# A change to a kernel

A Trainium2 kernel in raw Bass. Each change is traced through the code before it is run; then its result is given, and at the end why.

## The inputs

From the reference program:

~~~python
D_MODEL = 1024
BATCH = 1
SEQ = 1024
DEPTH = 2
GRID_W = 64
CTX_LEN = 256
ATT_HEADS = 8
ATT_KV_HEADS = 2
ATT_HEAD_DIM = 64
ATT_WIDTH = ATT_HEADS * ATT_HEAD_DIM
KV_WIDTH = ATT_KV_HEADS * ATT_HEAD_DIM
WINDOW = 128
BLOCK = 128
ROPE_BASE = 10000.0
M_HEADS = 4
M_HEAD_DIM = 128
M_WIDTH = M_HEADS * M_HEAD_DIM
CONV_K = 5
CHUNK = 128
N_DIR = 2
MIX_WIDTH = ATT_WIDTH + M_WIDTH
EPS = 1e-6
SPLIT_SIZES = (ATT_WIDTH, KV_WIDTH, KV_WIDTH, ATT_WIDTH, M_WIDTH, M_WIDTH, M_WIDTH, M_WIDTH, M_WIDTH, N_DIR * M_HEADS, N_DIR * M_HEADS)
IN_COLS = 2 * ATT_WIDTH + 2 * KV_WIDTH + 5 * M_WIDTH + 2 * N_DIR * M_HEADS
DEPTH_2 = 1
MIX_WIDTH_2 = D_MODEL
N_MIXERS = 4
GROUP_WIDTH = MIX_WIDTH_2 // N_MIXERS
ATT_HEADS_2 = 4
ATT_VDIM = GROUP_WIDTH // ATT_HEADS_2
ATT_QK = ATT_VDIM // 2
Q_BLOCK = 128
CONV_WIDTH = 31
CONV_GROUPS = 4
FNET_GROUPS = 4
SGU_CHUNK = 128
SGU_GROUPS = 4
D_FF = 4 * D_MODEL
A_COLS = 3 * GROUP_WIDTH
B_COLS = 2 * GROUP_WIDTH
C_COLS = GROUP_WIDTH
def setup_inputs(seed=0):
    out = dict(first_inputs(seed))
    for name, value in second_inputs(seed + 1).items():
        if name != "x":
            out[name + "_2"] = value
    return out
def setup_inputs(seed=0):
    import zlib
    import numpy as np
    out = dict(_drawn_inputs(seed))
    spreads = {}
    factors = {'norm_g': 4.315, 'conv_b': 24.695, 'sink': 8.0, 'head_g': 5.747}
    for name, (base, spread) in spreads.items():
        noise = np.random.default_rng([zlib.crc32(name.encode()), seed]).standard_normal(out[name].shape)
        drawn = base * np.exp(spread * noise) if base else spread * noise
        out[name] = __import__('jax').numpy.asarray(drawn.astype(out[name].dtype))
    for name, factor in factors.items():
        out[name] = (out[name] * factor).astype(out[name].dtype)
    return out
~~~

## The kernel

This version passes the check below. Parts that the changes do not touch are left out, as marked.

~~~python
from contextlib import ExitStack
import numpy as np
import concourse.bass as bass
from concourse import mybir
F32 = mybir.dt.float32
BF16 = mybir.dt.bfloat16
F16 = mybir.dt.float16
F32R = mybir.dt.float32r
ACT = mybir.ActivationFunctionType
ALU = mybir.AluOpType
AX_X = mybir.AxisListType.X
P = 128
D_MODEL = 1024
KT = D_MODEL // P
SEQ, CTX = 1024, 256
NX, NC = SEQ // P, CTX // P
NTOK = SEQ + CTX
NTILE = NX + NC
DEPTH = 2
HEADS, KV, DH = 8, 2, 64
MH, MD = 4, 128
MW = MH * MD
# ... lines 23 to 38 left out
SMALL = 3264
# ... lines 40 to 42 left out
        self.sem, self.base, self.n = sem, 0, 0
# ... lines 44 to 49 left out
def host_constants():
# ... lines 51 to 99 left out
    high, low = np.repeat([1, 1, 0, 0], 32), np.repeat([0, 0, 1, 1], 32)
    rows, four = np.arange(P)[:, None, None], np.arange(4)[None, :, None]
# ... lines 102 to 104 left out
    high, low = np.repeat([1, 0, 1, 0], 32), np.repeat([0, 1, 0, 1], 32)
    out["rep"] = np.concatenate([rep_q, np.stack([copy * high, copy * low], 1).astype(f)[:, None]], 1)
    return out
def pairs(eng, n, body):
    for t in range(2):
        body(t, t)
    with eng.Fori(1, n) as i:
        for u in range(2):
            body(2 * i + u, u)
def host_layout(inputs):
    f = np.float32
    def rows(w):
        return w.reshape(w.shape[0] // P, P, w.shape[1]).transpose(1, 0, 2)
# ... lines 118 to 120 left out
    def spread(v):
        return np.broadcast_to(v[None], (P,) + v.shape)
    i = {k: np.asarray(v) for k, v in inputs.items()}
    o = dict(host_constants())
# ... lines 125 to 132 stand in the diff
    for d in range(2):
# ... lines 134 to 140 left out
    for w in i["w_in"]:
        aq, ak, av, az, mq, mk, mv, mo, mz, mi, mf, _ = np.split(w, cut, 1)
# ... lines 143 to 145 left out
        w_ft.append(np.stack([rows(m) for m in [ak] + q + sum([np.split(m, 4, 1) for m in (az, mq, mk)], [])]))
# ... lines 147 to 150 left out
    two = {k[:-2]: v[0] for k, v in i.items() if k.endswith("_2") and k != "final_g_2"}
# ... lines 152 to 168 left out
        at = DH * (g % 2)
# ... lines 170 to 175 left out
def build(nc, A, out):
    with ExitStack() as ctx:
        def sb(name, shape, dt=F32):
            return ctx.enter_context(nc.sbuf_tensor(f"{name}_sb", shape, dt))
        ident = sb("ident", [P, P])
        rot = sb("rot", [P, P])
        small = sb("small", [P, SMALL])
# ... lines 183 to 186 left out
        scc = sb("scc", [P, KT, 2])
        mod = sb("mod", [P, 2, 2 * KT])
        norm_g = sb("norm_g", [P, DEPTH, KT])
        mod_scale = sb("mod_scale", [P, 2, KT])
        pick = small[:, 1024 + 3 * NTILE * 36:][:, 0:2 * P].rearrange("p (v m) -> p v m", v=2)
        gate_rows = small[:, 0:D_MODEL]
# ... lines 193 to 211 left out
        ARENA = 47700
        arena = sb("arena", [P, ARENA])
        arena_at = nc.sbuf_base - 4 * ARENA
        XH, XL, V_TM, TW, TS = 0, 10240, 20480, 22016, 38400
        QT, KR, CST, ROWS, TRIG, ROPE, ACC = 26112, 31232, 33920, 36504, 39064, 41112, 42904
# ... lines 217 to 222 left out
        def part(at, *shape):
            n = int(np.prod(shape))
            assert at + n <= ARENA, (at, shape)
            return shaped(arena[:, at:at + n], shape)
# ... lines 227 to 230 left out
        def apart(name, at, *shape):
            n = int(np.prod(shape))
            assert at + n <= ARENA, (at, shape)
            return shaped(nc.alloc_sbuf_tensor_at(f"{name}_sb", [P, n], F32, offset=arena_at + 4 * at)[:, :], shape)
# ... lines 235 to 250 stand in the diff
        q_t = part(QT, 4, NTILE, P)
# ... lines 252 to 290 left out
        gate, gate_c, final_g = part(ACC, D_MODEL), part(ACC + 1024, D_MODEL), part(ACC + 1024, D_MODEL)
        sq_junk = part(ROWS, D_MODEL)
        sq_last = part(ROWS + 1024, D_MODEL)
        ps = ctx.enter_context(nc.psum_tensor("ps", [P, 8, 512], F32))
# ... lines 295 to 376 left out
        x_dram = [A["xall"]] + [dram(f"x_{l + 1}", [NTILE, P, D_MODEL]) for l in range(DEPTH)]
        def layer_tiles(l):
            return NTILE if l < DEPTH - 1 else NX
        def first_block_layer(l, block, sems):
            def sem(name):
                sems.append(nc.alloc_semaphore(name=f"{name}_{l}"))
                return sems[-1]
# ... lines 384 to 387 left out
            const_ld = sem("const_ld")
            CONSTS = [(ident[:, :], "ident"), (rot[:, :], "rot"), (sel[:, :, :], "sel"), (tri[:, :, :], "tri"),
                      (cc[:, :, :], "cc"), (pick[64:66, :, :], "pick"), (norm_g[:, :, :], "norm_g"),
                      (conv_w[:, :, :, :], "conv_w"), (conv_b[:, :, :], "conv_b"), (gate_b[:, :, :], "gate_b"),
# ... lines 392 to 405 stand in the diff
            pads = sem_per_layer("pads")
# ... lines 407 to 432 left out
            p_w, p_fg = sem_per_layer("p_w"), sem_per_layer("p_fg")
# ... lines 434 to 440 stand in the diff
                    body(b, b, WIN, WIN)
                with eng.Fori(1, NX // 2 - 1) as i:
# ... lines 443 to 448 left out
            def tm_products():
                made = []
# ... lines 451 to 454 left out
            def tm_evacuated(i):
                of = tm_products()
# ... lines 457 to 459 left out
            def mlstm_steps(step, ctx_outputs):
                for j in range(NTILE):
                    tiles = (NX + j, NTILE - 1 - j) if j < NC else (j - NC, NX - 1 - (j - NC))
                    after = None if j == NTILE - 1 else NX + j + 1 if j < NC - 1 else j + 1 - NC
                    step(j, tiles, ctx_outputs or j >= NC, after, ctx_outputs or j >= NC - 1)
            @block.sync
            def _(sp):
# ... lines 467 to 484 stand in the diff
                    def store(i, b, t):
                        evacuated, n = tm_evacuated(i)
                        to, width = targets[b](t)
                        sp.wait_ge(evacuated, n)
# ... lines 489 to 500 stand in the diff
                                sp.dma_start(ft_raw[n % 2], A["w_ft"][l, n - 1]).then_inc(ft_w[l][n % 2], 16)
                        if i >= 3:
                            store(i - 3, *made[i - 3])
                    for i in range(TM_ALL - 3, TM_ALL):
                        store(i, *made[i])
                def ft(l):
                    sp.wait_ge(nt_tr, NTILE)
                    sp.dma_start(cos_t, A["cos"]).then_inc(ft_trig[l], 16)
                    sp.dma_start(sin_t, A["sin"]).then_inc(ft_trig[l], 16)
# ... lines 510 to 531 left out
                def mlstm(l):
# ... lines 533 to 537 left out
                    def step(j, tiles, outputs, next_tile, next_outputs):
# ... lines 539 to 544 left out
                        if j == 1:
                            sp.wait_ge(a_out[l], nt)
                            sp.dma_start(w_out, A["w_out"][l]).then_inc(p_w[l], 16)
                    mlstm_steps(step, nt > NX)
                def output(l):
                    nt = layer_tiles(l)
                    if l == DEPTH - 1:
                        sp.dma_start(final_g, A["final_g"]).then_inc(p_fg[l], 16)
                    sp.wait_ge(m_h[l], 2 * nt)
                    sp.wait_ge(m_del[l], 2 * NTILE)
                    sp.wait_ge(m_w[l], 2 * nt)
# ... lines 556 to 562 stand in the diff
                        sp.dma_start(x_dram[l + 1][t], x_new[u]).then_inc(p_store[l][u], 16)
                    def next_loads(t, u):
                        sp.wait_ge(p_hz[l], t + 1)
# ... lines 566 to 584 stand in the diff
                norm_tm(l)
                ft(l)
                attention(l)
                mlstm(l)
# ... lines 589 to 610 stand in the diff
                                           start=True, stop=True)
                    mm.then_inc(gt_mm, 1)
                def norm_tm(l):
                    def turn(t):
                        u = t % 2
                        pe.wait_ge(nt_xs, t + 1)
                        if t >= 2:
                            pe.wait_ge(nt_ev_act, t - 1)
                            pe.wait_ge(nt_ev_dve, t - 1)
                        for k in range(KT):
                            mm = pe.transpose(ps[:, 2 * u + k // 4, (k % 4) * P:(k % 4 + 1) * P],
                                              xt[t % 3][:, k * P:(k + 1) * P], ident[:, :])
# ... lines 623 to 629 stand in the diff
                            pe.wait_ge(*tm_evacuated(i - 4))
                        for k in range(KT):
                            at, hi, lo = ps[:, 4 + i % 4, 0:TM_WIDTH[b]], xn_hi[:, k, t, :], xn_lo[:, k, t, :]
                            pe.matmul(at, hi, tm_hi[b][:, k, :], start=k == 0, stop=False)
# ... lines 634 to 648 stand in the diff
                        pe.wait_ge(*tm_evacuated(i))
                    pe.wait_ge(nt_ev_act, NTILE)
                    pe.wait_ge(nt_ev_dve, NTILE)
# ... lines 652 to 655 left out
                    def tile(n, ntok):
# ... lines 657 to 660 left out
                        for c, at in enumerate(range(0, ntok, 512)):
                            size = min(512, ntok - at)
                            for k in range(KT):
                                to, hi, lo = ps[:, 3 * u + c, 0:size], ft_hi[u][:, k, :], ft_lo[u][:, k, :]
# ... lines 665 to 836 left out
                def output(l):
                    nt = layer_tiles(l)
                    def turn(t, u):
                        pe.wait_ge(p_hz[l], t + 1)
                        if not isinstance(t, int) or t >= 2:
                            pe.wait_ge(p_ev[l], t - 1)
                        for j in range(MH):
                            mm = pe.transpose(ps[:, 4 + u, j * P:(j + 1) * P], h_z[u][:, j * P:(j + 1) * P], ident[:, :])
                        mm.then_inc(p_tr[l], 1)
# ... lines 846 to 856 left out
                    def product(t, u):
                        pe.wait_ge(p_ev[l], t + 1)
                        pe.wait_ge(p_att[l], t - 1)
                        pe.wait_ge(p_gated[l], t - 1)
                        for c in range(2):
                            for k in range(KT):
# ... lines 863 to 868 stand in the diff
                    pe.wait_ge(m_h[l], 2 * nt)
                    pe.wait_ge(m_c[l], 2 * NTILE)
                    turn(0, 0)
                    turn(1, 1)
# ... lines 873 to 888 stand in the diff
# ... lines 889 to 892 left out
            def _(dve):
                def bcast(col, n):
                    return col.unsqueeze(2).to_broadcast([col.shape[0], col.shape[1], n])
                def setup():
# ... lines 897 to 899 left out
# ... lines 900 to 905 stand in the diff
                    dve.tensor_scalar(stat[:, 1, c:c + 1], stat[:, 0, c:c + 1], 1.0 / D_MODEL, EPS, ALU.mult, ALU.add).then_inc(nt_ms, 1)
                    dve.wait_ge(nt_rs, t + 1)
                    dve.tensor_scalar(xt[t % 3], xt[t % 3], stat[:, 2, c:c + 1], None, ALU.mult).then_inc(nt_xs, 1)
# ... lines 909 to 931 stand in the diff
                    dve.wait_ge(gt_mm, 1)
                    dve.wait_ge(mqk_out[0], 16 * MH)
                    for v in range(n_v):
# ... lines 935 to 952 stand in the diff
                            dve.wait_ge(tm_out[i % 4], 16 * (i // 4))
                        got = ps[:, 4 + i % 4, :]
                        if b == 1:
                            ins = dve.tensor_copy(tm_st[i % 4], got)
                        else:
                            dve.tensor_copy(tm_st[i % 4][:, 0:MD], got[:, 0:MD])
# ... lines 959 to 982 stand in the diff
# ... lines 983 to 987 left out
                def low_ft(n):
                    u = n % 2
                    dve.wait_ge(ft_w_hi, n)
                    dve.tensor_tensor(ft_lo[u], ft_raw[u], ft_hi[u].bitcast(F32), ALU.subtract).then_inc(ft_w_lo, 1)
# ... lines 992 to 1147 left out
                    def rows(g):
                        return slice(g * DH, (g + 1) * DH)
# ... lines 1150 to 1240 left out
                def output(l):
                    nt = layer_tiles(l)
                    def heads_norm(t, u):
# ... lines 1244 to 1253 left out
                    def residual(t, u, gate):
# ... lines 1255 to 1262 left out
                        dve.tensor_tensor(x_new[u], gated, x_in[u], ALU.add).then_inc(p_new[l], 1)
                        if l == DEPTH - 1:
                            dve.wait_ge(f_sq, t + 1)
                            dve.tensor_scalar(stat[:, 1, 4:5], stat[:, 0, 4:5], 1.0 / D_MODEL, EPS, ALU.mult, ALU.add).then_inc(f_ms, 1)
                            dve.wait_ge(f_rs, t + 1)
                            dve.scalar_tensor_tensor(out=x_new[u], in0=x_new[u], scalar=stat[:, 2, 4:5], in1=final_g,
                                                     op0=ALU.mult, op1=ALU.mult).then_inc(f_x, 1)
                    if l == DEPTH - 1:
# ... lines 1271 to 1287 stand in the diff
                mlstm(l)
                output(l)
            @block.scalar
            def _(act):
                def modulation():
                    if l == 0:
                        act.wait_ge(const_ld, CONST_ALL)
                        act.activation(scc[:, :, :], cc[:, :, :], ACT.Silu).then_inc(silu_c, 1)
                def high_tm(b):
                    act.wait_ge(tm_w[b], 16)
                    act.activation(tm_hi[b], tm_raw[b], ACT.Copy).then_inc(tm_w_hi, 1)
                def high_ft(n):
                    u = n % 2
                    act.wait_ge(ft_w[l][u], 16 * ((n + 1) // 2))
                    act.activation(ft_hi[u], ft_raw[u], ACT.Copy).then_inc(ft_w_hi, 1)
                def norm_tm(l):
                    def squares(t):
                        act.wait_ge(nt_ld[t % 3], 16 * (t // 3) + 16)
# ... lines 1306 to 1324 stand in the diff
                            act.wait_ge(tm_out[i % 4], 16 * (i // 4))
                        if b == 0:
                            ins = act.activation(tm_st[i % 4], ps[:, 4 + i % 4, :], ACT.Silu)
# ... lines 1328 to 1348 stand in the diff
                            evacuate(i, b)
# ... lines 1350 to 1631 left out
            def sem(name):
                sems.append(nc.alloc_semaphore(name=f"{name}_{number}"))
                return sems[-1]
# ... lines 1635 to 1666 left out
            xn_hi, xn_lo = sem("xn_hi"), sem("xn_lo")
# ... lines 1668 to 1684 left out
                def load_x(t, u):
                    if not isinstance(t, int) or t >= 2:
                        sp.wait_ge(x_ld[u], 8 * (t - u) if not isinstance(t, int) else 16 * (t // 2))
                    sp.dma_start(x_res[:, t, :], x_dram[DEPTH][t]).then_inc(x_ld[u], 16)
# ... lines 1689 to 1715 left out
                def next_loads(g, u):
                    sp.wait_ge(up_mm, FT * g)
                    load_up(g + 1, 1 - u)
                    sp.wait_ge(dn_mm, 16 * g)
                    load_down(g)
# ... lines 1721 to 1736 left out
                def store(t, u):
                    sp.wait_ge(out_ready, t + 1)
                    sp.dma_start(out[t], out_s[u]).then_inc(out_st[u], 16)
# ... lines 1740 to 2019 left out
                def scale_rows(n, xs, t, u):
                    s = norm_sems[n]
                    mean_square(n, t)
                    dve.wait_ge(s["rs"], t + 1)
                    if not isinstance(t, int) or t >= 2:
                        dve.wait_ge(s["tr"], t - 1)
                    dve.tensor_scalar(xs[u], x_res[:, t, :], stat[:, 2, bass.ds(t, 1)], None, ALU.mult).then_inc(s["xs"], 1)
# ... lines 2027 to 2134 left out
                    def residual(t, u):
                        dve.wait_ge(wo_mm, t + 1)
                        dve.tensor_tensor(x_res[:, t, :], x_res[:, t, :], ps_flat[:, 2048 + 1024 * u:3072 + 1024 * u], ALU.add).then_inc(x_add, 1)
# ... lines 2138 to 2225 left out
                def high(t):
                    s = norm_sems["2"]
                    act.wait_ge(s["ev_act"], t + 1)
                    act.wait_ge(s["ev_dve"], t + 1)
                    for n in range(2):
                        ins = act.activation(xn2_hi[n][:, :, bass.ts(t, P)], xn2_raw[:, 4 * n:4 * n + 4, bass.ts(t, P)], ACT.Copy)
                    ins.then_inc(xn_hi, 1)
# ... lines 2233 to 2296 left out
                    def evacuate(s, h):
                        act.wait_ge(d_t, s + 1)
                        act.activation(w_t[h % 2].rearrange("p n q -> p (n q)"), ps_flat[:, 2048:3072], ACT.Copy).then_inc(d_t_act, 1)
# ... lines 2300 to 2427 left out
                    def low(t):
                        pool.wait_ge(xn_hi, t + 1)
                        for n in range(2):
                            cols = bass.ts(t, P)
                            ins = pool.tensor_tensor(xn2_lo[n][:, :, cols], xn2_raw[:, 4 * n:4 * n + 4, cols], xn2_hi[n][:, :, cols].bitcast(F32),
                                                     ALU.subtract)
                        ins.then_inc(xn_lo, 1)
# ... lines 2435 to 2493 left out
~~~

## The check

Each version is built for the chip and then run in the instruction-level simulator with its race detector on. The run must end, and the outputs must be finite and agree with the reference within bounds. A version can fail by a data race, a semaphore race, a deadlock, NaN or inf, wrong values, a read of memory that it has not written, or a refusal by the build. The simulator fills memory that was never written with NaN and refuses most reads of bytes that still belong to an earlier tile.

## Change 1, to the kernel above

~~~diff
--- before.py
+++ after.py
@@ -125,8 +125,12 @@
     o["wmask"] = (o["wmask"].view(np.uint32) >> 16).astype(np.uint16)
     o["xall"] = np.concatenate([i["x"][0], i["ctx"][0]], 0).reshape(NTILE, P, D_MODEL)
     o["cc"] = np.stack([cols(i["c"][0]), cols(i["c_ctx"])], 2)
-    o["w_ada"] = np.stack([np.stack([rows(w[:, 512 * b:512 * b + 512]) for b in range(6)]) for w in i["w_ada"]])
-    o["b_ada"] = np.broadcast_to(i["b_ada"][None], (2,) + i["b_ada"].shape)
+    o["w_ada"] = i["w_ada"].reshape(DEPTH, KT, P, 3 * D_MODEL)
+    b_ada = np.zeros((DEPTH, P, 2, 512), f)
+    for n in range(6):
+        for v in range(2):
+            b_ada[:, 32 * (n % 4) + v, n // 4] = i["b_ada"][:, 512 * n:512 * (n + 1)]
+    o["b_ada"] = b_ada
     o["norm_g"], o["conv_b"], o["head_g"] = cols(i["norm_g"]), cols(i["conv_b"]), cols(i["head_g"])
     o["conv_w"] = cols(i["conv_w"]).transpose(0, 1, 3, 2)
     gate = np.zeros((36, DEPTH, 2), f)
@@ -235,16 +239,19 @@
         xn_hi, xn_lo = rounded("xn1_hi", XH, KT, NTILE, P), rounded("xn1_lo", XL, KT, NTILE, P)
         xn_hi_flat, xn_lo_flat = [x.rearrange("p k t n -> p k (t n)") for x in (xn_hi, xn_lo)]
         v_tm = part(V_TM, NTILE + 2, P)
-        ada_w = [part(XH + 4096 * u, KT, 512) for u in range(2)]
-        ada_b, mod_rows = arena[0:2, XL:XL + 3 * D_MODEL], arena[0:2, XL + 3 * D_MODEL:XL + 5 * D_MODEL]
+        ada_first = ([part(XL + 2048 * u, 2 * D_MODEL) for u in range(4)], [part(TW + at, D_MODEL) for at in (3072, 7168)],
+                     part(XL + 8192, 2, 512), part(XL + 9216, 512))
+        ada_late = [part(ROWS + 2048 + 2048 * u, 2 * D_MODEL) for u in range(2)]
+        ada_next = (ada_late, [w[:, 0:D_MODEL] for w in ada_late], part(ACC + 2048, 2, 512), part(ACC + 3072, 512))
         tm_raw = [part(TW + 8192 * (b % 2), KT, n) for b, n in enumerate(TM_WIDTH)]
         tm_lo = [rounded(f"tm_lo{b}", TW + 8192 * (b % 2), KT, n) for b, n in enumerate(TM_WIDTH)]
         tm_hi = [rounded(f"tm_hi{b}", TW + 8192 * (b % 2) + 4096, KT, n) for b, n in enumerate(TM_WIDTH)]
         xt = [part(TS + 1024 * u, D_MODEL) for u in range(3)]
-        xf = [apart(f"xf{u}", TS + 3072 + 1024 * u, KT, P) for u in range(2)]
+        xm = [apart(f"xm{u}", TS + 3072 + 2048 * u, KT, 2 * P) for u in range(2)]
+        x_hat = part(XH, KT, NTILE, P)
         gates_tm = part(TS + 3072, NTILE, 4, 32)
-        junk = part(TS + 5120, D_MODEL)
-        tm_st = [part(TS + 6144 + 512 * u, MW) for u in range(4)]
+        junk = part(V_TM, D_MODEL)
+        tm_st = [part(TS + 7168 + 512 * u, MW) for u in range(4)]
         ft_raw = [part(TW + 2048 * u, KT, P) for u in range(2)]
         ft_lo = [rounded(f"ft_lo{u}", TW + 2048 * u, KT, P) for u in range(2)]
         ft_hi = [rounded(f"ft_hi{u}", TW + 2048 * u + 1024, KT, P) for u in range(2)]
@@ -392,14 +399,17 @@
                       (head_g[:, :, :], "head_g"), (sink[:, :, :], "sink")]
             CONST_ALL = 16 * len(CONSTS)
             setup_dve = sem("setup_dve")
-            ada_ld, ada_use = [sem(f"ada_ld{u}") for u in range(2)], sem("ada_use")
-            silu_c, ada_b_ld, ada_row = sem("silu_c"), sem("ada_b_ld"), sem("ada_row")
-            mod_tr, mod_col, ada_done = sem("mod_tr"), sem("mod_col"), sem("ada_done")
+            silu_c = sem("silu_c")
+            def ada_sems(when, bufs):
+                made = {n: sem(f"ada_{n}_{when}") for n in ("use", "b_ld", "row", "tr", "mod")}
+                return {**made, "ld": [sem(f"ada_ld{u}_{when}") for u in range(bufs)]}
+            ada_own = ada_sems("own", 4) if l == 0 else None
+            ada_after = ada_sems("after", 2) if l < DEPTH - 1 else None
             gt_mm, gt_ev = sem("gt_mm"), sem("gt_ev")
             tm_w, tm_w_hi, tm_w_lo = [sem(f"tm_w{b}") for b in range(4)], sem("tm_w_hi"), sem("tm_w_lo")
             nt_ld = [sem(f"nt_ld{u}") for u in range(3)]
             nt_sq, nt_ms, nt_rs, nt_xs, nt_tr = [sem(n) for n in ("nt_sq", "nt_ms", "nt_rs", "nt_xs", "nt_tr")]
-            nt_ev_act, nt_ev_dve, nt_hi, nt_lo = [sem(n) for n in ("nt_ev_act", "nt_ev_dve", "nt_hi", "nt_lo")]
+            nt_ev_act, nt_ev_dve, nt_mod, nt_hi, nt_lo = [sem(n) for n in ("nt_ev_act", "nt_ev_dve", "nt_mod", "nt_hi", "nt_lo")]
             tm_mm, tm_ev_act, tm_ev_dve = sem("tm_mm"), sem("tm_ev_act"), sem("tm_ev_dve")
             tm_out = [sem(f"tm_out{u}") for u in range(4)]
             gt_zero = sem("gt_zero")
@@ -434,7 +444,7 @@
             p_x, p_o, p_z, p_store = [sem_per_slot(n) for n in ("p_x", "p_o", "p_z", "p_store")]
             p_sig, p_sum, p_hg, p_sq, p_ms, p_rs, p_hn, p_hz, p_tr, p_ev, p_att, p_mm, p_gated, p_new = [sem_per_layer(n) for n in (
                 "p_sig", "p_sum", "p_hg", "p_sq", "p_ms", "p_rs", "p_hn", "p_hz", "p_tr", "p_ev", "p_att", "p_mm", "p_gated", "p_new")]
-            f_sq, f_ms, f_rs, f_x = sem("f_sq"), sem("f_ms"), sem("f_rs"), sem("f_x")
+            f_sq, f_ms, f_rs, f_x = [sem(n) for n in ("f_sq", "f_ms", "f_rs", "f_x")] if l == DEPTH - 1 else 4 * [None]
             def query_blocks(eng, body):
                 nt = layer_tiles(l)
                 for b in range(2):
@@ -467,18 +477,36 @@
                 if l == 0:
                     for view, name in CONSTS:
                         sp.dma_start(view, A[name]).then_inc(const_ld, 16)
+                def load_main(of, s, bufs, k):
+                    n = len(bufs)
+                    if k >= n:
+                        sp.wait_ge(s["use"], k - n + 1)
+                    sp.dma_start(bufs[k % n], A["w_ada"][of, k][:, 0:2 * D_MODEL]).then_inc(s["ld"][k % n], 16)
+                def load_gate(of, s, bufs, k):
+                    sp.wait_ge(s["use"], KT + max(0, k - 1))
+                    sp.dma_start(bufs[k % 2], A["w_ada"][of, k][:, 2 * D_MODEL:]).then_inc(s["ld"][k % 2], 16)
+                def load_x(t):
+                    if t >= 3:
+                        sp.wait_ge(nt_tr, t - 2)
+                    sp.dma_start(xt[t % 3], x_dram[l][t]).then_inc(nt_ld[t % 3], 16)
                 def modulation():
-                    sp.dma_start(ada_b, A["b_ada"][:, l, :]).then_inc(ada_b_ld, 16)
-                    for n in range(6):
-                        if n >= 2:
-                            sp.wait_ge(ada_use, n - 1)
-                        sp.dma_start(ada_w[n % 2], A["w_ada"][l, n]).then_inc(ada_ld[n % 2], 16)
-                        if n == 1:
-                            for u in range(3):
-                                sp.dma_start(xt[u], x_dram[l][u]).then_inc(nt_ld[u], 16)
-                            sp.dma_start(tm_raw[0], A["w_tm0"][l]).then_inc(tm_w[0], 16)
+                    for t in range(3):
+                        load_x(t)
+                    if l == 0:
+                        sp.dma_start(ada_first[2], A["b_ada"][l]).then_inc(ada_own["b_ld"], 16)
+                        for k in range(4):
+                            load_main(l, ada_own, ada_first[0], k)
+                    sp.dma_start(tm_raw[0], A["w_tm0"][l]).then_inc(tm_w[0], 16)
+                    if l == 0:
+                        for k in range(4, KT):
+                            load_main(l, ada_own, ada_first[0], k)
+                            load_x(k - 1)
                 def norm_tm(l):
+                    if l == 0:
+                        load_x(7)
                     sp.dma_start(tm_raw[1], A["w_tm1"][l]).then_inc(tm_w[1], 16)
+                    for t in range(8 if l == 0 else 3, NTILE):
+                        load_x(t)
                     targets = (lambda t: (z_dram[l][t], MW), lambda t: (o_dram[l][t], MW),
                                lambda t: (mv_dram[l][t, :, 0:3, :].rearrange("p h d -> p (h d)"), 3 * MD),
                                lambda t: (mv_dram[l][t, :, 3, :], MD))
@@ -489,12 +517,11 @@
                         sp.dma_start(to, tm_st[i % 4][:, 0:width]).then_inc(tm_out[i % 4], 16)
                     made = tm_products()
                     for i, (b, t) in enumerate(made):
-                        if b == 0 and t + 3 < NTILE:
-                            sp.wait_ge(nt_tr, t + 1)
-                            sp.dma_start(xt[t % 3], x_dram[l][t + 3]).then_inc(nt_ld[t % 3], 16)
                         if t == 0 and b in (1, 2):
                             sp.wait_ge(tm_mm, i)
                             sp.dma_start(tm_raw[b + 1], A[f"w_tm{b + 1}"][l]).then_inc(tm_w[b + 1], 16)
+                        if l == 0 and b == 1 and t < KT:
+                            load_gate(l, ada_own, ada_first[1], t)
                         if t == 0 and b == 3:
                             sp.wait_ge(tm_mm, i)
                             for n in (1, 2):
@@ -556,7 +583,7 @@
                     def load(t, u):
                         sp.dma_start(o_in[u], o_dram[l][t]).then_inc(p_o[l][u], 16)
                         sp.dma_start(z_in[u], z_dram[l][t]).then_inc(p_z[l][u], 16)
-                    def load_x(t, u):
+                    def load_in(t, u):
                         sp.dma_start(x_in[u], x_dram[l][t]).then_inc(p_x[l][u], 16)
                     def store(t, u):
                         sp.wait_ge(p_new[l], t + 1) if l == 0 else sp.wait_ge(f_x, t + 1)
@@ -566,19 +593,32 @@
                         load(t + 2, u)
                     for t in range(2):
                         load(t, t)
-                        load_x(t, t)
+                        load_in(t, t)
+                    if l < DEPTH - 1:
+                        sp.dma_start(ada_next[2], A["b_ada"][l + 1]).then_inc(ada_after["b_ld"], 16)
+                        for k in range(2):
+                            load_main(l + 1, ada_after, ada_next[0], k)
                     next_loads(0, 0)
-                    with sp.Fori(0, NX // 2 - 2) as i:
-                        for u in range(2):
-                            next_loads(2 * i + u + 1, 1 - u)
-                            store(2 * i + u, u)
-                            load_x(2 * i + u + 2, u)
+                    for t in range(NX - 4):
+                        next_loads(t + 1, 1 - t % 2)
+                        if l < DEPTH - 1:
+                            if t < 3:
+                                load_main(l + 1, ada_after, ada_next[0], 2 * t + 2)
+                                load_main(l + 1, ada_after, ada_next[0], 2 * t + 3)
+                            else:
+                                for k in range(2):
+                                    load_gate(l + 1, ada_after, ada_next[1], k)
+                        store(t, t % 2)
+                        load_in(t + 2, t % 2)
                     for t in range(NX - 4, nt):
+                        if l < DEPTH - 1 and t < NX - 1:
+                            for k in (2 * (t - 3), 2 * (t - 3) + 1):
+                                load_gate(l + 1, ada_after, ada_next[1], k)
                         if t + 3 < nt:
                             next_loads(t + 1, (t + 1) % 2)
                         store(t, t % 2)
                         if t + 2 < nt:
-                            load_x(t + 2, t % 2)
+                            load_in(t + 2, t % 2)
                     for u in range(2):
                         sp.wait_ge(p_store[l][u], 16 * (nt // 2))
                 modulation()
@@ -589,22 +629,29 @@
                 output(l)
             @block.tensor
             def _(pe):
-                def modulation():
-                    if l == 0:
-                        pe.wait_ge(silu_c, 1)
-                        pe.wait_ge(const_ld, CONST_ALL)
-                    for n in range(6):
-                        pe.wait_ge(ada_ld[n % 2], 16 * (n // 2 + 1))
-                        for k in range(KT):
-                            mm = pe.matmul(ps[0:2, n, :], scc[:, k, :], ada_w[n % 2][:, k, :], start=k == 0, stop=k == KT - 1)
-                        mm.then_inc(ada_use, 1)
-                    pe.wait_ge(ada_row, 4)
+                def ada_main(s, bufs, k, bank):
+                    n = len(bufs)
+                    pe.wait_ge(s["ld"][k % n], 16 * (k // n) + 16)
+                    for j in range(4):
+                        mm = pe.matmul(ps[32 * j:32 * j + 2, bank, :], scc[:, k, :], bufs[k % n][:, 512 * j:512 * (j + 1)],
+                                       start=k == 0, stop=k == KT - 1)
+                    mm.then_inc(s["use"], 1)
+                def ada_gate(s, bufs, k, bank):
+                    pe.wait_ge(s["ld"][k % 2], 16 * (KT // len(s["ld"])) + 16 * (k // 2) + 16)
+                    for j in range(2):
+                        mm = pe.matmul(ps[32 * j:32 * j + 2, bank, :], scc[:, k, :], bufs[k % 2][:, 512 * j:512 * (j + 1)],
+                                       start=k == 0, stop=k == KT - 1)
+                    mm.then_inc(s["use"], 1)
+                def ada_turn(s, rows, bank):
+                    pe.wait_ge(s["row"], 4)
                     for f in range(2 * KT):
-                        mm = pe.transpose(ps[:, 6, 2 * f:2 * f + 2], mod_rows[:, f * P:(f + 1) * P], ident[0:2, 0:2])
-                    mm.then_inc(mod_tr, 1)
+                        at = slice(32 * (f // 4), 32 * (f // 4) + 2)
+                        mm = pe.transpose(ps[:, bank, 2 * f:2 * f + 2], rows[at, (f % 4) * P:(f % 4 + 1) * P], ident[at, at])
+                    mm.then_inc(s["tr"], 1)
                 def spread_gates(l):
                     pe.wait_ge(ft_ev[l], F_TILES)
-                    pe.wait_ge(ada_row, 6)
+                    if l == 0:
+                        pe.wait_ge(ada_own["row"], 6)
                     for v in range(2 if l < DEPTH - 1 else 1):
                         for n in range(2):
                             mm = pe.matmul(ps[:, 4 + 2 * v + n, :], pick[64:66, v, :], gate_rows[64:66, 512 * n:512 * (n + 1)],
@@ -623,7 +670,7 @@
                         mm.then_inc(nt_tr, 1)
                     def product(i, b, t):
                         if b == 0:
-                            pe.wait_ge(nt_lo, t + 1)
+                            pe.wait_ge(nt_lo, t // 2 + 1)
                         if t == 0:
                             pe.wait_ge(tm_w_lo, b + 1)
                         if i >= 4:
@@ -634,15 +681,32 @@
                             pe.matmul(at, hi, tm_lo[b][:, k, :], start=False, stop=False)
                             mm = pe.matmul(at, lo, tm_hi[b][:, k, :], start=False, stop=k == KT - 1)
                         mm.then_inc(tm_mm, 1)
-                    pe.wait_ge(ada_done, 1)
-                    turn(0)
-                    turn(1)
+                    if l == 0:
+                        pe.wait_ge(const_ld, CONST_ALL)
+                        turn(0)
+                        turn(1)
+                        pe.wait_ge(silu_c, 1)
+                        ada_main(ada_own, ada_first[0], 0, 6)
+                        turn(2)
+                        for k in range(1, 5):
+                            ada_main(ada_own, ada_first[0], k, 6)
+                        for k in range(5, KT):
+                            turn(k - 2)
+                            ada_main(ada_own, ada_first[0], k, 6)
+                        ada_turn(ada_own, ada_first[3], 7)
+                        turned_x = 6
+                    else:
+                        for t in range(3):
+                            turn(t)
+                        turned_x = 3
                     for i, (b, t) in enumerate(tm_products()):
-                        if b == 0 and t + 2 < NTILE:
-                            turn(t + 2)
+                        if b == 0 and t + turned_x < NTILE:
+                            turn(t + turned_x)
                         if b == 1 and t == 0:
-                            pe.wait_ge(nt_lo, NTILE)
+                            pe.wait_ge(nt_lo, NTILE // 2)
                         product(i, b, t)
+                        if l == 0 and b == 1 and 1 <= t <= KT:
+                            ada_gate(ada_own, ada_first[1], t - 1, 0)
                 def ft(l):
                     nt = layer_tiles(l)
                     for i in range(TM_ALL - 4, TM_ALL):
@@ -863,6 +927,16 @@
                                 mm = pe.matmul(ps[:, 2 * u + c, :], mix_st[u][:, k, :], w_out[:, k, 512 * c:512 * (c + 1)],
                                                start=k == 0, stop=k == KT - 1)
                         mm.then_inc(p_mm[l], 1)
+                    def modulation(t):
+                        if l < DEPTH - 1:
+                            if t < 4:
+                                for k in (2 * t, 2 * t + 1):
+                                    ada_main(ada_after, ada_next[0], k, 6)
+                            elif t < 8:
+                                if t == 4:
+                                    ada_turn(ada_after, ada_next[3], 7)
+                                for k in (2 * t - 8, 2 * t - 7):
+                                    ada_gate(ada_after, ada_next[1], k, 6)
                     pe.wait_ge(p_w[l], 16)
                     for t in range(2):
                         first_half(t, t)
@@ -873,16 +947,12 @@
                     second_half(0, 0)
                     second_half(1, 1)
                     turn(2, 0)
-                    last = NX // 2 if nt > NX else NX // 2 - 1
-                    with pe.Fori(1, last) as i:
-                        turn(2 * i + 1, 1)
-                        product(2 * i, 0)
-                        turn(2 * i + 2, 0)
-                        product(2 * i + 1, 1)
-                    turn(nt - 1, 1)
-                    product(nt - 2, 0)
-                    product(nt - 1, 1)
-                modulation()
+                    modulation(0)
+                    for t in range(2, nt):
+                        if t + 1 < nt:
+                            turn(t + 1, (t + 1) % 2)
+                        product(t, t % 2)
+                        modulation(t - 1)
                 norm_tm(l)
                 ft(l)
                 spread_gates(l)
@@ -900,6 +970,27 @@
                     dve.wait_ge(const_ld, CONST_ALL)
                     dve.tensor_copy(ident_bf[:, :], ident[:, :]).then_inc(setup_dve, 1)
                     dve.tensor_scalar(neg_sink[:, :, :], sink[:, :, :], -1.0, None, ALU.mult).then_inc(setup_dve, 1)
+                def rows_of(s, of, rows, bias, bank):
+                    dve.wait_ge(s["b_ld"], 16)
+                    dve.wait_ge(s["use"], KT)
+                    for j in range(4):
+                        at = slice(32 * j, 32 * j + 2)
+                        dve.tensor_tensor(rows[at, :], ps[at, bank, :], bias[at, 0, :], ALU.add).then_inc(s["row"], 1)
+                def columns_of(s, of, bank):
+                    dve.wait_ge(s["tr"], 1)
+                    if of == 0:
+                        dve.wait_ge(const_ld, CONST_ALL)
+                    got = ps[:, bank, 0:4 * KT].rearrange("p (k v) -> p v k", v=2)
+                    dve.tensor_copy(mod[:, :, :], got).then_inc(s["mod"], 1)
+                    dve.wait_ge(s["mod"], 1)
+                    dve.scalar_tensor_tensor(out=mod_scale[:, :, :], in0=mod[:, :, KT:2 * KT], scalar=1.0,
+                                             in1=norm_g[:, of, :].unsqueeze(1).to_broadcast([P, 2, KT]), op0=ALU.add, op1=ALU.mult).then_inc(s["mod"], 1)
+                def gate_rows_of(s, bias, bank):
+                    dve.wait_ge(s["use"], 2 * KT)
+                    for j in range(2):
+                        at = slice(32 * j, 32 * j + 2)
+                        dve.tensor_tensor(gate_rows[64:66, 512 * j:512 * (j + 1)], ps[at, bank, :], bias[at, 1, :], ALU.add)\
+                            .then_inc(s["row"], 1)
                 def scale_rows(t):
                     c = t % 8
                     dve.wait_ge(nt_sq, t + 1)
@@ -909,23 +1000,6 @@
                 def low_tm(b):
                     dve.wait_ge(tm_w_hi, b + 1)
                     dve.tensor_tensor(tm_lo[b], tm_raw[b], tm_hi[b].bitcast(F32), ALU.subtract).then_inc(tm_w_lo, 1)
-                def modulation():
-                    for t in range(3):
-                        scale_rows(t)
-                    low_tm(0)
-                    dve.wait_ge(ada_b_ld, 16)
-                    for n in range(6):
-                        dve.wait_ge(ada_use, n + 1)
-                        to = mod_rows[:, 512 * n:512 * (n + 1)] if n < 4 else gate_rows[64:66, 512 * (n - 4):512 * (n - 3)]
-                        dve.tensor_tensor(to, ps[0:2, n, :], ada_b[:, 512 * n:512 * (n + 1)], ALU.add).then_inc(ada_row, 1)
-                    dve.wait_ge(mod_tr, 1)
-                    if l == 0:
-                        dve.wait_ge(const_ld, CONST_ALL)
-                    got = ps[:, 6, 0:4 * KT].rearrange("p (k v) -> p v k", v=2)
-                    dve.tensor_copy(mod[:, :, :], got).then_inc(mod_col, 1)
-                    dve.wait_ge(mod_col, 1)
-                    dve.scalar_tensor_tensor(out=mod_scale[:, :, :], in0=mod[:, :, KT:2 * KT], scalar=1.0,
-                                             in1=norm_g[:, l, :].unsqueeze(1).to_broadcast([P, 2, KT]), op0=ALU.add, op1=ALU.mult).then_inc(ada_done, 1)
                 def spread_gates(l):
                     n_v = 2 if l < DEPTH - 1 else 1
                     dve.wait_ge(ft_mm[l], F_TILES)
@@ -935,18 +1009,23 @@
                         ins = dve.tensor_copy((gate, gate_c)[v], ps_flat[:, 2048 + 1024 * v:3072 + 1024 * v])
                     ins.then_inc(gt_ev, 1)
                 def norm_tm(l):
-                    def modulate(t):
-                        u, v = t % 2, int(t >= NX)
+                    def keep(t):
                         dve.wait_ge(nt_tr, t + 1)
-                        if t >= 2:
-                            dve.wait_ge(nt_lo, t - 1)
-                        for k in range(4, KT):
-                            ins = dve.tensor_scalar(xf[u][:, k, :], ps[:, 2 * u + 1, (k - 4) * P:(k - 3) * P],
+                        dve.tensor_copy(x_hat[:, 4:8, t, :], ps[:, 2 * (t % 2) + 1, :].rearrange("p (k n) -> p k n", k=4)).then_inc(nt_ev_dve, 1)
+                    def modulate(p):
+                        v = int(2 * p >= NX)
+                        dve.wait_ge(nt_ev_act, 2 * p + 2)
+                        dve.wait_ge(nt_ev_dve, 2 * p + 2)
+                        if p >= 2:
+                            dve.wait_ge(nt_lo, p - 1)
+                        for k in range(KT):
+                            ins = dve.tensor_scalar(xm[p % 2][:, k, :].rearrange("p (t n) -> p t n", t=2), x_hat[:, k, 2 * p:2 * p + 2, :],
                                                     mod_scale[:, v, k:k + 1], mod[:, v, k:k + 1], ALU.mult, ALU.add)
-                        ins.then_inc(nt_ev_dve, 1)
-                    def low(t):
-                        dve.wait_ge(nt_hi, t + 1)
-                        dve.tensor_tensor(xn_lo[:, :, t, :], xf[t % 2], xn_hi[:, :, t, :].bitcast(F32), ALU.subtract).then_inc(nt_lo, 1)
+                        ins.then_inc(nt_mod, 1)
+                    def low(p):
+                        dve.wait_ge(nt_hi, p + 1)
+                        dve.tensor_tensor(xn_lo[:, :, 2 * p:2 * p + 2, :].rearrange("p k t n -> p k (t n)"), xm[p % 2],
+                                          xn_hi[:, :, 2 * p:2 * p + 2, :].rearrange("p k t n -> p k (t n)").bitcast(F32), ALU.subtract).then_inc(nt_lo, 1)
                     def evacuate(i, b, t):
                         dve.wait_ge(tm_mm, i + 1)
                         if i >= 4:
@@ -959,24 +1038,60 @@
                             dve.tensor_copy(v_tm[:, t + 1 if t < NX else t + 2, :], got[:, MD:MD + P])
                             ins = dve.tensor_copy(gates_tm[:, t, :, 0:MH], got[:, MD + P:MD + P + 4 * MH].rearrange("p (n h) -> p n h", n=4))
                         ins.then_inc(tm_ev_dve, 1)
+                    if l == 0:
+                        for t in range(3):
+                            scale_rows(t)
+                        for t in range(3):
+                            keep(t)
+                        for t in range(3, 6):
+                            scale_rows(t)
+                            keep(t)
+                        low_tm(0)
+                        rows_of(ada_own, 0, ada_first[3], ada_first[2], 6)
+                        columns_of(ada_own, 0, 7)
+                        dve.wait_ge(ada_own["mod"], 2)
+                        modulate(0)
+                        scale_rows(6)
+                        low(0)
+                        keep(6)
+                        scale_rows(7)
+                        modulate(1)
+                        low(1)
+                        for t in range(7, NTILE):
+                            keep(t)
+                            if t + 1 < NTILE:
+                                scale_rows(t + 1)
+                            if t < 9:
+                                modulate(t - 5)
+                                low(t - 5)
+                        modulate(4)
+                        low(4)
+                        low_tm(1)
+                    else:
+                        scale_rows(0)
+                        scale_rows(1)
+                        for t in range(NTILE):
+                            if t + 2 < NTILE:
+                                scale_rows(t + 2)
+                            keep(t)
+                            if t == 0:
+                                low_tm(0)
+                            if t % 2:
+                                modulate(t // 2)
+                                low(t // 2)
+                            if t == 6:
+                                low_tm(1)
+                    dve.wait_ge(nt_lo, NTILE // 2)
                     dve.memset(v_tm[:, 0, :], 0.0)
                     dve.memset(v_tm[:, NX + 1, :], 0.0).then_inc(pads[l], 1)
-                    modulate(0)
-                    for t in range(NTILE):
-                        if t + 1 < NTILE:
-                            modulate(t + 1)
-                        low(t)
-                        if t + 3 < NTILE:
-                            scale_rows(t + 3)
-                        if t == 5:
-                            low_tm(1)
-                    dve.wait_ge(nt_lo, NTILE)
                     dve.memset(gates_tm, 0.0).then_inc(gt_zero, 1)
                     for i, (b, t) in enumerate(tm_products()):
                         if b == 1:
                             evacuate(i, b, t)
                             if t == 4:
                                 low_tm(2)
+                            if l == 0 and t == 9:
+                                gate_rows_of(ada_own, ada_first[2], 0)
                         if b == 2 and t == 4:
                             low_tm(3)
                         if b == 3:
@@ -1271,17 +1386,18 @@
                         dve.wait_ge(p_fg[l], 16)
                     for t in range(3):
                         heads_norm(t, t % 2)
-                    def tile(t, u):
-                        heads_norm(t + 3, 1 - u)
-                        residual(t, u, gate)
-                    pairs(dve, NX // 2 - 2, tile)
-                    for t in range(NX - 4, nt):
+                    for t in range(nt):
                         if t + 3 < nt:
                             heads_norm(t + 3, (t + 3) % 2)
+                        if l < DEPTH - 1 and t == 4:
+                            rows_of(ada_after, l + 1, ada_next[3], ada_next[2], 6)
+                        if l < DEPTH - 1 and t == 5:
+                            columns_of(ada_after, l + 1, 7)
                         residual(t, t % 2, gate if t < NX else gate_c)
+                    if l < DEPTH - 1:
+                        gate_rows_of(ada_after, ada_next[2], 6)
                 if l == 0:
                     setup()
-                modulation()
                 norm_tm(l)
                 ft(l)
                 attention(l)
@@ -1306,19 +1422,12 @@
                         if t > 0:
                             act.wait_ge(nt_sq, t)
                         act.activation(junk, xt[t % 3], ACT.Square, accum_out=stat[:, 0, t % 8:t % 8 + 1]).then_inc(nt_sq, 1)
-                    def modulate(t):
-                        u, v = t % 2, int(t >= NX)
+                    def keep(t):
                         act.wait_ge(nt_tr, t + 1)
-                        if t >= 2:
-                            act.wait_ge(nt_lo, t - 1)
-                        for k in range(4):
-                            ins = act.activation(xf[u][:, k, :], ps[:, 2 * u, k * P:(k + 1) * P], ACT.Identity,
-                                                 bias=mod[:, v, k:k + 1], scale=mod_scale[:, v, k:k + 1])
-                        ins.then_inc(nt_ev_act, 1)
-                    def high(t):
-                        act.wait_ge(nt_ev_act, t + 1)
-                        act.wait_ge(nt_ev_dve, t + 1)
-                        act.activation(xn_hi[:, :, t, :], xf[t % 2], ACT.Copy).then_inc(nt_hi, 1)
+                        act.activation(x_hat[:, 0:4, t, :], ps[:, 2 * (t % 2), :].rearrange("p (k n) -> p k n", k=4), ACT.Copy).then_inc(nt_ev_act, 1)
+                    def high(p):
+                        act.wait_ge(nt_mod, p + 1)
+                        act.activation(xn_hi[:, :, 2 * p:2 * p + 2, :].rearrange("p k t n -> p k (t n)"), xm[p % 2], ACT.Copy).then_inc(nt_hi, 1)
                     def evacuate(i, b):
                         act.wait_ge(tm_mm, i + 1)
                         if i >= 4:
@@ -1328,21 +1437,46 @@
                         else:
                             ins = act.activation(tm_st[i % 4][:, 0:3 * MD], ps[:, 4 + i % 4, 0:3 * MD], ACT.Copy)
                         ins.then_inc(tm_ev_act, 1)
+                    nt = layer_tiles(l)
                     for t in range(3):
                         squares(t)
-                    high_tm(0)
-                    act.wait_ge(ada_done, 1)
-                    nt = layer_tiles(l)
-                    for t in range(NTILE + 2):
-                        if t < NTILE:
-                            modulate(t)
-                            high(t)
+                    if l == 0:
+                        for t in range(3):
+                            keep(t)
+                        for t in range(3, 6):
+                            squares(t)
+                            keep(t)
+                        high_tm(0)
+                        for t in range(6, 9):
+                            squares(t)
+                        high(0)
+                        keep(6)
+                        squares(9)
+                        high(1)
+                        for t in range(7, NTILE):
+                            keep(t)
+                            evacuate(t - 7, 0)
+                            if t < 9:
+                                high(t - 5)
+                        high(4)
+                        high_tm(1)
+                        for t in range(3, nt):
+                            evacuate(t, 0)
+                    else:
+                        for t in range(NTILE):
+                            keep(t)
                             if t + 3 < NTILE:
                                 squares(t + 3)
-                            if t == 4:
+                            if t == 0:
+                                high_tm(0)
+                            if t % 2:
+                                high(t // 2)
+                            if t == 5:
                                 high_tm(1)
-                        if 2 <= t < nt + 2:
-                            evacuate(t - 2, 0)
+                            if t >= 4:
+                                evacuate(t - 4, 0)
+                        for t in range(NTILE - 4, nt):
+                            evacuate(t, 0)
                     high_tm(2)
                     for i, (b, t) in enumerate(tm_products()):
                         if b == 2:
~~~

### Trace

1. The diff in order.
 - Host: `w_ada` becomes [2, 8, 128, 3072]. `b_ada` becomes [2, 128, 2, 512], with chunk n at partition 32*(n%4)+v, half n//4.
 - Arena: new `ada_first`, `ada_late`, `ada_next`, `xm`, `x_hat`; `junk` moves to V_TM and `tm_st` to TS+7168.
 - Semaphores: `ada_own`, `ada_after`, `nt_mod`; `f_*` exist only in the last layer.
 - sync: `load_main`, `load_gate`, `load_x`; the output loop is unrolled with loads for layer l+1.
 - tensor: `ada_main`, `ada_gate` (bank 6, or bank 0 for own gates), `ada_turn` (bank 7); norm_tm is interleaved; the output loop is unrolled.
 - vector: `rows_of`, `columns_of`, `gate_rows_of`, `keep`, and pairwise `modulate`/`low`.
 - scalar: `keep`, pairwise `high`, new order of evacuations.

2. Arena in words. XH is 0..10240, XL 10240..20480, V_TM 20480..22016, TW 22016..38400, TS from 38400. `xt` is 38400..41472, `xm` 41472..45568, and `tm_st` 45568..47616, below 47700. `gates_tm` (41472..42752) overlays `xm[0]`, but its memset follows `dve.wait_ge(nt_lo, NTILE // 2)`, and low(4) follows high(4). `junk` overlays `v_tm`; scale_rows(9) waits for nt_sq 10, so every square is done before the v_tm memsets.

3. `x_hat` and `xn_hi` both start at XH with one layout. Does high(p) destroy unread data? It writes tiles 2p and 2p+1 after `act.wait_ge(nt_mod, p + 1)`, and modulate(p) alone reads them. That closes it. For reuse of `xm[p%2]`, modulate(p) waits nt_lo p-1, and low waits nt_hi.

4. Does the l=0 startup block? SP loads x0..2, bias, main 0..3, `tm_raw[0]`, then main 4 (use 1), x3 (tr 1), main 5 (use 2), x4 (tr 2), main 6 (use 3), x5 (tr 3), main 7 (use 4), x6 (tr 4). PE does turn 0 and 1, main 0, turn 2, main 1..4, then turns 3, 4, 5 interleaved with main 5, 6, 7. Each needed load precedes any blocked one. x7 and x8 need tr 5 and 6, met by turns 4 and 5. ACT squares(8) can finish, then high(0).
 DVE keep(6) needs turn(6), which PE issues before product(0) and which needs xs 7 from scale_rows(6), placed earlier. x9 needs tr 7, from that turn. ACT's loop trip t=7 needs product(0), which needs nt_lo 1 and tm_w_lo 1. Trip t=9 evacuates product 2, which needs nt_lo 2, already given by low(1). No cycle.

5. PSUM at startup. Main sums use bank 6 at partitions 0, 32, 64, 96, separate quadrants, so each `start` clears only its own bits. Product 2 writes bank 6 and product 3 bank 7 with no evacuation wait. Product 0 waits nt_lo 1, which DVE gives after `rows_of` and `columns_of`, so the reads are finished.

6. `ada_turn` transposes from row starts 0, 32, 64 and 96, all into bank 7 on all partitions. The Trainium skill's PSUM page says different row tiles must not write one bank at the same time and that software must separate them. Switches occur at f=4, 8 and 12, with no wait. This is a possible collision on silicon; whether the simulator's detector models overlap of two PE writes is not settled by the printed lines. It stays open as a secondary risk.

7. Own gate sums. The SP loads into TW+3072..4096 and TW+7168..8192 begin after `sp.wait_ge(tm_mm, i)` at b=1, t=0, so the b=0 weights are finished. `tm_raw[2]` (width 384) ends at TW+3072 and `tm_hi[2]` at TW+7168, so they are disjoint. Counts: buffer 0 had main 0 and 4, so 32; gate 0 waits 16*2+0+16 = 48; gate 7 waits 32+48+16 = 96 on buffer 1. These match. SP's load_gate(7) waits use 14, given by gate 5 after product (1,6); stores already issued let that product run. Bank 0 was last used by turn 8, whose evacuation is implied by nt_lo 5.

8. What does `gate_rows_of(ada_own, ada_first[2], 0)` read? It waits `use` 16 and adds `bias[at, 1, :]` for partitions 0:2 and 32:34. The bias is `part(XL + 8192, 2, 512)`, so half 1 is XL+8704..XL+9216. `xn_lo` is `rounded("xn1_lo", XL, KT, NTILE, P)`, all of XL..XL+10240, with index k*1280 + t*128.
 Then k=6, t=8..9 is XL+8704..8960, written by low(4). k=7, t=0..1 is XL+8960..9216, written by low(0). Both write all 128 partitions.

9. Does anything preserve or reload that bias? The sole l=0 load is `sp.dma_start(ada_first[2], A["b_ada"][l])`, at the start. `gate_rows_of` runs at b=1, t=9, after `dve.wait_ge(nt_lo, NTILE // 2)`. All lows are therefore done on every schedule, and half 1 holds rounding residuals of the normalized activations. The removed `modulation` added all six bias chunks before norm_tm started writing `xn_lo`. Half 0 is still safe: `rows_of` precedes low(0).
 The access is ordered and finite, so no race or NaN arises. On a chip, the layer 0 gate vectors would lose `b_ada[2048:3072]` and gain small residuals. These rows go through `pick` into `gate` and `gate_c`, which scale the whole residual branch of layer 0.

10. Is the same mistake in the l+1 path? `ada_next[2]` is at ACC+2048 = 44952..45976, beyond `gate_c` (ending 44952), with rows at 45976..46488. Weight buffers are at 38552..42648, beyond `sq_last` (ending 38552) and below ACC 42904. Other output buffers are defined in lines left out. `ada_late` gate counts: two buffers, 16*4+16*(k//2)+16, starting at 80; matches four main loads each.
 PE modulation(t) covers main 0..7 at t=0..3 and gates at t=4..7. SP issues main 2..7 in trips 0..2, gates 0 and 1 in trip 3, and 2..7 at t=4..6. DVE reads bank 6 at t=4 before residual(4). Gate 0 reuses bank 6 only after `ada_turn`'s row wait of 4. That path holds as printed.

11. Operands. `rows_of` keeps equal start partitions for all operands. `gate_rows_of` has one PSUM and one SBUF input both at 0 or 32, and output at 64. DVE moves `x_hat` SBUF to SBUF. All are legal.

12. Weighing. The overwritten gate bias is certain on every schedule. How large `b_ada` is does not appear in the printed lines. The row-tile transposes into bank 7 are the lesser, possible fault. The forecast is a comparison failure through wrong values.

Verdict before the run: it gives wrong values (chance of passing: 13 in 100).

### Result

The version failed with a data race.

~~~text
PsumBankConflict: PSUM bank conflict (core 0): PE WRITE(ps) and the earlier PE WRITE(ps) both use PSUM bank 7, partitions 0-31, and nothing orders them: the earlier instruction is PE instruction #84 and engine PE is only synchronized with PE instructions through #80. PSUM collision: two Tensor Engine matmuls from different row tiles (stationary operands at SBUF partitions 0 and 32, tiling mode 32x128) write the same PSUM bank quadrant (partitions 0-127 and 0-127) without ordering. The PE array runs different row tiles of one tiling mode concurrently; on trn2 this is NRT error 1004 (PSUM_COLLISION) at 4 or more fp32 columns per matmul and silently wrong sums at 1-2 columns.
Prior Instruction I-584 :  PE Matmult out=[dt.float32@ps_set+3590:[[4096, 128], [1, 2]]] in=[dt.float32@ident_sb_set:[[128, 2], [1, 2]], dt.float32@arena_sb_set+19840:[[47700, 2], [1, 128]]] start_tensor_calc=True stop_tensor_calc=True is_transpose=True tile_size=(32, 128) tile_position=(0, 0) 
Current Instruction I-585 :  PE Matmult out=[dt.float32@ps_set+3592:[[4096, 128], [1, 2]]] in=[dt.float32@ident_sb_set+4128:[[128, 2], [1, 2]], dt.float32@arena_sb_set+1545856:[[47700, 2], [1, 128]]] start_tensor_calc=True stop_tensor_calc=True is_transpose=True tile_size=(32, 128) tile_position=(32, 0) 
~~~

## Trying a fix

Step 6 found it: I-584 (f=3, row tile 0) and I-585 (f=4, row tile 32) of `ada_turn` write bank 7 unordered. One repair is a completion wait at each tile switch. Steps 8 and 9's overwritten gate bias needs a fresh copy too.

~~~diff
--- before.py
+++ after.py
@@ -241,5 +241,5 @@
         v_tm = part(V_TM, NTILE + 2, P)
         ada_first = ([part(XL + 2048 * u, 2 * D_MODEL) for u in range(4)], [part(TW + at, D_MODEL) for at in (3072, 7168)],
-                     part(XL + 8192, 2, 512), part(XL + 9216, 512))
+                     part(XL + 8192, 2, 512), part(XL + 9216, 512), part(TS, 2, 512))
         ada_late = [part(ROWS + 2048 + 2048 * u, 2 * D_MODEL) for u in range(2)]
         ada_next = (ada_late, [w[:, 0:D_MODEL] for w in ada_late], part(ACC + 2048, 2, 512), part(ACC + 3072, 512))
@@ -521,4 +521,7 @@
                             sp.wait_ge(tm_mm, i)
                             sp.dma_start(tm_raw[b + 1], A[f"w_tm{b + 1}"][l]).then_inc(tm_w[b + 1], 16)
+                        if l == 0 and b == 1 and t == 0:
+                            sp.wait_ge(nt_tr, NTILE)
+                            sp.dma_start(ada_first[4], A["b_ada"][l]).then_inc(ada_own["b_ld"], 16)
                         if l == 0 and b == 1 and t < KT:
                             load_gate(l, ada_own, ada_first[1], t)
@@ -645,8 +648,11 @@
                 def ada_turn(s, rows, bank):
                     pe.wait_ge(s["row"], 4)
-                    for f in range(2 * KT):
-                        at = slice(32 * (f // 4), 32 * (f // 4) + 2)
-                        mm = pe.transpose(ps[:, bank, 2 * f:2 * f + 2], rows[at, (f % 4) * P:(f % 4 + 1) * P], ident[at, at])
-                    mm.then_inc(s["tr"], 1)
+                    for j in range(4):
+                        if j > 0:
+                            pe.wait_ge(s["tr"], j)
+                        at = slice(32 * j, 32 * j + 2)
+                        for f in range(4 * j, 4 * j + 4):
+                            mm = pe.transpose(ps[:, bank, 2 * f:2 * f + 2], rows[at, (f % 4) * P:(f % 4 + 1) * P], ident[at, at])
+                        mm.then_inc(s["tr"], 1)
                 def spread_gates(l):
                     pe.wait_ge(ft_ev[l], F_TILES)
@@ -978,5 +984,5 @@
                         dve.tensor_tensor(rows[at, :], ps[at, bank, :], bias[at, 0, :], ALU.add).then_inc(s["row"], 1)
                 def columns_of(s, of, bank):
-                    dve.wait_ge(s["tr"], 1)
+                    dve.wait_ge(s["tr"], 4)
                     if of == 0:
                         dve.wait_ge(const_ld, CONST_ALL)
@@ -1092,5 +1098,6 @@
                                 low_tm(2)
                             if l == 0 and t == 9:
-                                gate_rows_of(ada_own, ada_first[2], 0)
+                                dve.wait_ge(ada_own["b_ld"], 32)
+                                gate_rows_of(ada_own, ada_first[4], 0)
                         if b == 2 and t == 4:
                             low_tm(3)
~~~

Each row tile's last transpose raises `tr`, the next tile waits for it, and `columns_of` waits for all 4, in both layers' paths. The second bias load lands in `xt[0]`, idle after `nt_tr` reaches `NTILE`, and its increment follows the wait for 16 through PE's products. No wait closes a cycle. The risk is a left-out user of TS at that time, or a further fault in the left-out output lines that the early stop hid. Chance of passing: 77 in 100.

The patched version deadlocked.

~~~text
DeadlockException: Deadlock detected!
simulate(): machine quiescent with 42 timeline(s) still parked — deadlock:
  core 0 I-438: parked on SemWait { wait: SyncWait { sync_type: semaphore, id: 112, ant_name: Some("ada_use_after_0"), wait_mode: sem_ge_imm, wait_value: Some(9), wait_reg: None }, receive_overhead_ns: 0 }
  core 0 I-5385: parked on DeviceAcquire { device: Engine { engine: PE, component: WAIT_STAGE }, role: OTHER, parts: DeviceParts { mask: 65535, mode: 0 } }
  core 0 I-5385: parked on SemWait { wait: SyncWait { sync_type: semaphore, id: 114, ant_name: Some("ada_row_after_0"), wait_mode: sem_ge_imm, wait_value: Some(4), wait_reg: None }, receive_overhead_ns: 29 }
  core 0 I-5386: parked on DeviceAcquire { device: Engine { engine: PE, component: WAIT_STAGE }, role: OTHER, parts: DeviceParts { mask: 65535, mode: 0 } }
[cut]
~~~

### A second try, on top of the first

The first fault is gone: bank 7's collision no longer stops the run, and a second fault that it hid shows in layer 0's output. SP's I-438 waits for `ada_use_after_0` 9, which fits `load_gate` k=2 at t=4. That count comes from gate 0, which PE issues in `modulation(4)` after `ada_turn`; I-5385 waits there for `ada_row_after_0` 4. DVE's `rows_of` stands at t=4 behind `heads_norm(7, 1)`, which very likely waits for tile 7. SP loads tile 7 in `next_loads(5, 1)`, placed behind the stuck `load_gate`. The cycle closes through SP. The rest of the list is cut. One repair is to issue the tile loads before the gate loads, as the first four turns already do. The same order of calls repeats at t=5 and 6, in the same loop.

~~~diff
--- before.py
+++ after.py
@@ -615,9 +615,9 @@
                         load_in(t + 2, t % 2)
                     for t in range(NX - 4, nt):
+                        if t + 3 < nt:
+                            next_loads(t + 1, (t + 1) % 2)
                         if l < DEPTH - 1 and t < NX - 1:
                             for k in (2 * (t - 3), 2 * (t - 3) + 1):
                                 load_gate(l + 1, ada_after, ada_next[1], k)
-                        if t + 3 < nt:
-                            next_loads(t + 1, (t + 1) % 2)
                         store(t, t % 2)
                         if t + 2 < nt:
~~~

`next_loads(5, 1)` waits only for `p_hz` 6, which `heads_norm(5, 1)` in DVE's turn 2 leads to. Tile 7 then arrives, `rows_of` gives 4 rows, `ada_turn` and gates 0 and 1 run, and `use` reaches 10. Turns 5 and 6 follow the same order, with every store and `load_in` still behind them. What remains is an overlap of `ada_late` or `gate_rows` with buffers in left-out lines, or a race or wrong values later in the run. Chance of passing: 77 in 100.

The patched version passed the check.

The pass bears out both orders: waits at the three row-tile switches, and tile loads before gate loads. It cures the fault; the three switches can no longer overlap. That `heads_norm(7, 1)` waits for tile 7 is inferred; its waits stand in lines left out. No run tested the bias reload alone, and none was on a chip. The first forecast's "No wait closes a cycle" was false: the change already held one.

## Why change 1 failed

The rule that decides the first fault is in the message and on the Trainium skill's PSUM page: different row tiles must not write one bank × quadrant at the same time, and software must order them. Issue order does not. Before the change every transpose read `mod_rows` from partitions 0:2, one row tile. A chip would be exposed too: at two columns per transpose the page gives silently wrong sums.

The second rule: on an in-order queue, a wait must not stand ahead of a load that the awaited work needs. The output loop had no modulation loads before.

The trace in hindsight. Step 6 found the transposes and the rule, but left them "open as a secondary risk", unsure whether the detector models two PE writes. Straight-line code with no wait at the switch breaks the rule on every schedule, and the switch comes before the overwritten bias is read. Step 12 therefore ranked the faults wrongly.

Steps 8 and 9 are right that the bias loses half 1 to `xn_lo`. The patched version reloads it into `part(TS, 2, 512)`; the effect of that fault alone was not run.

Step 10's "That path holds as printed" is false. It matched counts and turns, but did not follow SP's queue order at t = 4, where `load_gate` stood ahead of `next_loads(5, 1)`. The first try's run deadlocked in that path, and the pass came with the order of those two calls exchanged.

To carry over. When small transposes or matmuls start at different SBUF partition groups, list the row tile, tiling mode and PSUM bank × quadrant of each pair, and treat an unordered change of row tile of one tiling mode in one bank × quadrant as a fault even on one engine's queue. When loads with waits are added to a queue, check that no load needed by the awaited work stands behind them.
